# A change to a kernel

A Trainium2 kernel in raw Bass. Each change is traced through the code before it is run; then its result is given, and at the end why.

## The inputs

From the reference program:

~~~python
D_MODEL = 1024
BATCH = 1
SEQ = 512
DEPTH = 2
GRID_W = 64
CTX_LEN = 256
HEAD_DIM = 64
N_Q_HEADS = 8
N_KV_HEADS = 2
Q_GROUP = N_Q_HEADS // N_KV_HEADS
ATTN_W = N_Q_HEADS * HEAD_DIM
KV_W = N_KV_HEADS * HEAD_DIM
POOL_WINDOWS = (2, 4, 8, 16)
N_POOL_GROUPS = len(POOL_WINDOWS)
POOL_W = D_MODEL // 2
POOL_GROUP_W = POOL_W // N_POOL_GROUPS
CONV_W = D_MODEL // 2
CONV_K = 31
N_BRANCHES = 3
Q_END = ATTN_W
K_END = Q_END + KV_W
V_END = K_END + KV_W
P_END = V_END + POOL_W
C_END = P_END + 2 * CONV_W
IN_W = C_END + N_BRANCHES * D_MODEL
D_FF = -(-8 * D_MODEL // (3 * 256)) * 256
Q_BLOCK = 128
ROPE_THETA = 10000.0
EPS = 1e-6
kernel_name = 'hybrid_gqa_pool_conformer_prefix_dit'
_drawn_inputs = setup_inputs
def setup_inputs(seed: int = 0) -> dict:
    key = jax.random.key(seed)
    ks = jax.random.split(key, 32)
    f32 = jnp.float32
    D = D_MODEL
    def nrm(k, shape, scale):
        return jax.random.normal(k, shape, f32) * scale
    return {
        'x': nrm(ks[0], (BATCH, SEQ, D), 1.0),
        'c': nrm(ks[1], (BATCH, D), 1.0),
        'ctx': nrm(ks[2], (BATCH, CTX_LEN, D), 1.0),
        'c_ctx': nrm(ks[3], (D,), 1.0),
        'w_ada': nrm(ks[4], (DEPTH, D, 6 * D), 0.5 * D ** -0.5),
        'b_ada': nrm(ks[5], (DEPTH, 6 * D), 0.01),
        'g_pre1': 1.0 + nrm(ks[6], (DEPTH, D), 0.05),
        'g_post1': 1.0 + nrm(ks[7], (DEPTH, D), 0.05),
        'g_pre2': 1.0 + nrm(ks[8], (DEPTH, D), 0.05),
        'g_post2': 1.0 + nrm(ks[9], (DEPTH, D), 0.05),
        'w_in': nrm(ks[10], (DEPTH, D, IN_W), D ** -0.5),
        'q_norm': 1.0 + nrm(ks[11], (DEPTH, HEAD_DIM), 0.05),
        'k_norm': 1.0 + nrm(ks[12], (DEPTH, HEAD_DIM), 0.05),
        'w_attn_o': nrm(ks[13], (DEPTH, ATTN_W, D), ATTN_W ** -0.5),
        'pool_w': nrm(ks[14], (DEPTH, N_POOL_GROUPS, POOL_GROUP_W, POOL_GROUP_W), POOL_GROUP_W ** -0.5),
        'pool_scale': 1.0 + nrm(ks[15], (DEPTH, POOL_W), 0.05),
        'w_pool_o': nrm(ks[16], (DEPTH, POOL_W, D), POOL_W ** -0.5),
        'conv_dw': nrm(ks[17], (DEPTH, CONV_K, CONV_W), CONV_K ** -0.5),
        'conv_b': nrm(ks[18], (DEPTH, CONV_W), 0.01),
        'conv_ln_g': 1.0 + nrm(ks[19], (DEPTH, CONV_W), 0.05),
        'conv_ln_b': nrm(ks[20], (DEPTH, CONV_W), 0.01),
        'w_conv_o': nrm(ks[21], (DEPTH, CONV_W, D), CONV_W ** -0.5),
        'w_out': nrm(ks[22], (DEPTH, D, D), D ** -0.5),
        'w_ffn_in': nrm(ks[23], (DEPTH, D, 2 * D_FF), D ** -0.5),
        'w_ffn_out': nrm(ks[24], (DEPTH, D_FF, D), D_FF ** -0.5),
    }
def setup_inputs(seed=0):
    import zlib
    import numpy as np
    out = dict(_drawn_inputs(seed))
    spreads = {}
    factors = {'ctx': 4.27,
     'b_ada': 2.752,
     'g_post1': 2.727,
     'g_post2': 2.798,
     'q_norm': 8.0,
     'k_norm': 8.0,
     'pool_scale': 3.311,
     'conv_b': 8.0,
     'conv_ln_g': 4.166,
     'conv_ln_b': 28.013}
    for name, (base, spread) in spreads.items():
        noise = np.random.default_rng([zlib.crc32(name.encode()), seed]).standard_normal(out[name].shape)
        drawn = base * np.exp(spread * noise) if base else spread * noise
        out[name] = __import__('jax').numpy.asarray(drawn.astype(out[name].dtype))
    for name, factor in factors.items():
        out[name] = (out[name] * factor).astype(out[name].dtype)
    return out
~~~

## The kernel

This version passes the check below. Parts that the changes do not touch are left out, as marked.

~~~python
from contextlib import ExitStack, contextmanager
import numpy as np
import concourse.bass as bass
from concourse import mybir
F32 = mybir.dt.float32
F32R = mybir.dt.float32r
ACT = mybir.ActivationFunctionType
ALU = mybir.AluOpType
AX = mybir.AxisListType
P = 128
D = 1024
KT = D // P
CTX, LAT = 256, 512
T = CTX + LAT
LAYERS = 2
HD = 64
HEADS = 8
# ... lines 18 to 28 left out
ADA = 48
# ... lines 30 to 48 left out
V_QN, V_KN, V_PS, V_DW = 80, 81, 82, 86
V_CB = V_DW + BR * TAPS
V_LG, V_LB = V_CB + BR, V_CB + 2 * BR
# ... lines 52 to 71 left out
def build(nc, io, known):
# ... lines 73 to 79 left out
        def up(self, *name):
            self.n += 1
            if name:
                assert name not in noted, name
                noted[name] = (self.name, self.n, self.key)
            return self.sem, 1
# ... lines 86 to 117 left out
    with ctx:
        def sb(name, shape, dt=F32):
            return ctx.enter_context(nc.sbuf_tensor(name, [P] + shape, dt))
        def overlay(name, size, *layouts):
# ... lines 122 to 126 left out
            sb(name, [size // 4])
# ... lines 128 to 141 left out
        (qs, kk, vh, vl, pr, o_raw, pad1, oh, ol, yph, ypl, dh, dl, pad2, ych, ycl, mh, midh, midl,
         ns) = overlay(
            "region_m", 2 * half,
            [("q_split", [HEADS, T], F32R), ("k_split", [2 * KV, T], F32R), ("v_h", [6, P], F32R),
             ("v_l", [6, P], F32R), ("probs", [2, T], F32)],
            [("o_raw", [BR, 2 * T], F32)],
# ... lines 148 to 152 left out
            [("mid_h", [KT, T], F32R), ("mid_l", [KT, T], F32R)],
            [("norm_tmp", [7, T], F32)])
        hh, hl = sb("h_h", [KT, T], F32R), sb("h_l", [KT, T], F32R)
        raw = sb("w_raw", [RAW, KT * P])
        wh, wl = sb("w_h", [RING, KT * P], F32R), sb("w_l", [RING, KT * P], F32R)
        ada_raw = sb("ada_raw", [2, KT * P])
        t1, t2, t3 = (sb(n, [800]) for n in ("t1", "t2", "t3"))
        const = sb("const", [NC])
        vec = sb("vec", [LAYERS, NV])
        cvec, silu_c = sb("cvec", [KT, 2]), sb("silu_c", [KT, 2])
# ... lines 163 to 169 stand in the diff
        A = [psf[:, 0:1024], psf[:, 1024:2048]]
        B = psf[:, 2048:3072]
        O = psf[:, 3072:3584]
        DD = psf[:, 3584:4096]
        OD = psf[:, 3072:4096]
        def token_sum(kind, c, n):
            c += 2048 if kind in ("post1", "post2", "conv") else 3072
            return psf[:, c:c + n]
        ident, ones = const[:, C_ID:C_ID + P], const[:, C_ONE:C_ONE + P]
        blk, rot = const[:, C_BLK:C_BLK + P], const[:, C_ROT:C_ROT + P]
# ... lines 180 to 194 left out
        act_out = Tally("act_out")
        dve_tmp = Tally("dve_tmp")
        dve_lo = Tally("dve_lo")
        dve_out = Tally("dve_out")
        pool_norm = Tally("pool_norm")
        dve_tap = Tally("dve_tap")
        def lo_of(ly):
            return 0 if ly == 0 else CTX
        def chunks(lo):
            return ([(0, CTX, 1)] if lo == 0 else []) + [(CTX, T, 0)]
        def at(w, c0, c1):
            return w[:, 256 + c0:256 + c1]
# ... lines 207 to 213 stand in the diff
        def first_tile(n):
            return n // 2 + ADA_PE * (n % 2)
        def value_steps(us):
# ... lines 217 to 231 stand in the diff
        def norm_tile(n):
            return ns[:, (2, 3, 6)[n % 3]]
        block = ctx.enter_context(nc.Block())
        @block.sync
        def _(sp):
            eng_name[id(sp)] = "sp"
            total = LAYERS * SLABS
            def load(s, blocks, i=None):
                if s >= RAW or i is not None:
                    sp.wait_ge(split, s - RAW + 1 if i is None else i * RING + (s - RAW + 1))
# ... lines 242 to 285 left out
        def _(pool):
            eng_name[id(pool)] = "pool"
            def split_slab(s, i=None):
                pool.wait_ge(rounded.sem, s + 1 if i is None else i * RING + (s + 1))
                nc.gpsimd.tensor_tensor(wl[:, s % RING, :], raw[:, s % RAW, :], wh[:, s % RING, :],
                                        ALU.subtract).then_inc(split, 1)
# ... lines 292 to 314 left out
            def lows(ly, st, lo):
                for k in pool_lows:
                    pool.wait_ge(*seen("hh", ly, st, k))
                    nc.gpsimd.tensor_tensor(hl[:, k, lo:T], norm_tile(k)[:, lo:T], hh[:, k, lo:T],
                                            ALU.subtract).then_inc(*pool_norm.up("hl", ly, st, k))
# ... lines 320 to 337 left out
        def _(pe):
# ... lines 339 to 359 left out
            def gemm_pair(outs, slabs, k_ready, cols, i=None):
                n_k, kt = sum(nb for _, _, nb in slabs), 0
                for sa, sb, nb in slabs:
                    pe.wait_ge(split, sb + 1 if i is None else i * RING + (sb + 1))
# ... lines 364 to 386 left out
                    ins = nc.tensor.matmul(at(B if w == "B" else OD, c0, c1), mat, src(c0, c1), start=True, stop=True)
# ... lines 388 to 394 left out
            def head_sums(src, lo, col, per_tile):
                for t in range(lo // P, TT):
                    c = col + t * per_tile
                    ins = nc.tensor.matmul(token_sum("q", c, 2), src[:, t * P:(t + 1) * P],
                                           blk[:, 0:P:HD], start=True, stop=True)
                return ins
            def spread(lo, kind, *name, heads=1):
                take("B", "spread", *name)
                pe.wait_ge(*seen("rs", *name))
                rows = P // heads
                for t in range(lo // P, TT):
                    for h in range(heads):
                        c = TOK[kind] + t * heads + h
                        ins = nc.tensor.matmul(at(B, t * P, (t + 1) * P)[h * rows:(h + 1) * rows],
                                               token_rs[:, c:c + 1].to_broadcast([P, rows]), ident,
# ... lines 410 to 416 left out
            def t_cols(t):
                return lambda c0, c1: t[:, c0:c1]
# ... lines 419 to 425 left out
            for ly in range(LAYERS):
# ... lines 427 to 435 left out
                tiles = ["k", "v", "q0", "q1", "q2", "q3"]
                def finish(n):
                    c = full if n in "kv" else cols
                    if n == "v":
                        take("B", "vt", ly)
                        pe.wait_ge(*seen("vcopy", ly))
                        for k in range(6):
                            ins = nc.tensor.transpose(at(B, k * P, (k + 1) * P), t1[:, k * P:(k + 1) * P], ident)
                        ins.then_inc(*pe_done.up("vt", ly))
                    else:
# ... lines 446 to 448 left out
                        col, per = (TOK["k"], 2) if n == "k" else (TOK["q"] + 2 * int(n[1]), HEADS)
# ... lines 450 to 453 left out
                for n, name in enumerate(tiles):
                    w = n % 2
                    take(w, "gemm", ly, name)
                    if name == "v":
                        s = s0 + S_KV
                        gemm_pair(A, [(s, s + 1, 4), (s + 2, s + 3, 4)], pre_ready, full)
                    elif name != "k":
                        gemm(A[w], [(s0 + S_Q + n - 2, 8)], hh, hl, cols)
                    if n:
                        finish(tiles[n - 1])
                take(0, "cgate", ly, 0)
                gemm(A[0], [(s0 + S_CONV, 8)], hh, hl, cols)
                finish(tiles[-1])
                take(1, "cval", ly, 0)
                gemm(A[1], [(s0 + S_CONV + 1, 8)], hh, hl, cols)
                us = units(ly)
                def scores(u):
                    h, q0, nk, q, nq, b = us[u]
                    take(u % 2, "scores", ly, u)
                    if u == 0:
# ... lines 474 to 491 stand in the diff
                    h, q0, nk, q, nq, b = us[u]
                    if b == 0 and part == 0:
                        take("OD", "pvs", ly)
                        del last_use["OD"]
                    if part == 0:
                        take("O", "pv", ly, b)
                        if b == 0:
                            pe.wait_ge(*seen("tile", ly, "v"))
# ... lines 500 to 509 stand in the diff
                scores(0)
                plan = value_steps(us)
                for u in range(len(us) + 2):
                    if u + 1 < len(us):
                        scores(u + 1)
                    if 1 <= u <= len(us):
                        transposes(u - 1)
                    for step in plan.get(u, ()):
                        values(*step)
                for j in range(1, BR):
                    s = s0 + S_CONV + 2 * j
                    take(0, "cgate", ly, j)
                    gemm(A[0], [(s, 8)], hh, hl, cols)
                    take(1, "cval", ly, j)
                    gemm(A[1], [(s + 1, 8)], hh, hl, cols)
                def branch(b, xh, xl, j, i=None, parity=0, ready=None):
                    s = s0 + (S_P0, S_P1, S_P2)[b] + (2 * j if i is None else 2 * parity)
                    gemm(A[0], [(s, 8)], hh, hl, cols, i)
# ... lines 528 to 531 left out
                    gemm(A[1], [(s + 1, 4)], xh, xl, cols, i, ready)
# ... lines 533 to 545 left out
                for n, (kind, g) in enumerate(POOL_ORDER):
                    s = s0 + S_POOL + n
                    if kind == "u":
                        take(0, "pin", ly, g)
                        gemm(A[0], [(s, 8)], hh, hl, cols)
                    else:
                        take(1, "pout", ly, g)
                        gemm(A[1], [(s, 1)], dh[:].rearrange("p (a t) -> p a t", a=1),
                             dl[:].rearrange("p (a t) -> p a t", a=1), cols,
                             k_ready=lambda k: seen("dl", ly, g))
                for j in range(KT):
                    if j == 2:
                        sums(ones, lambda c0, c1: cacc[:, 0, c0:c1], cols, ("cysum", ly), "cmu", ly)
# ... lines 559 to 569 left out
                for j in range(KT):
                    take(j % 2, "out", ly, j)
                    gemm(A[j % 2], [(s0 + S_OUT + j, 8)], mh, ml, cols,
# ... lines 573 to 582 left out
                for g, nf in enumerate(GROUPS):
                    s = s0 + FF_IN[g]
                    def ff_in(i, ready=None):
                        if ready:
                            for name in ("ffa", "ffb"):
                                pe.wait_ge(*seen("free", name, ly, g, 1, i=i, back=1))
                            gemm_pair(A, [(s, s + 1, 8)], ready, cols, i)
                        for c in range(1 if ready else 0, 2):
                            pe.wait_ge(*seen("free", "ffa", ly, g, 1 - c, i=i, back=1 - c))
                            gemm(A[0], [(s + 2 * c, 8)], hh, hl, cols, i)
                            pe.wait_ge(*seen("free", "ffb", ly, g, 1 - c, i=i, back=1 - c))
                            gemm(A[1], [(s + 2 * c + 1, 8)], hh, hl, cols, i)
# ... lines 595 to 611 left out
        def _(act):
# ... lines 613 to 645 left out
            def root(kind, n, *name, scale=1.0):
                act.wait_ge(*seen("var", *name))
                buf = token_rs[:, TOK[kind]:TOK[kind] + n]
                nc.scalar.activation(buf, buf, ACT.Sqrt, scale=scale).then_inc(*act_tmp.up("rs", *name))
            def h_high(ly, st, lo, shift):
                for k in range(KT):
                    act.wait_ge(*seen("t", ly, st, k))
                    t = norm_tile(k)
                    for c0, c1, s in chunks(lo):
                        ins = nc.scalar.activation(t[:, c0:c1] if k in pool_lows else hh[:, k, c0:c1], t[:, c0:c1],
                                                   ACT.Identity, bias=mod[:, ly, shift + k, s:s + 1])
# ... lines 657 to 668 left out
            nc.scalar.activation(silu_c[:], cvec[:], ACT.Tanh, scale=0.5).then_inc(*act_tmp.up("ctanh"))
            act.wait_ge(c_row_loaded, 16)
            for n in range(2):
                nc.scalar.activation(psf[:, 1024 * n:1024 * (n + 1)], c_row[:, n, :], ACT.Tanh, scale=0.5).then_inc(
                    *act_tmp.up("c_tanh", n))
            for ly in range(LAYERS):
# ... lines 675 to 684 left out
                for n, name in enumerate(["k", "v", "q0", "q1", "q2", "q3"]):
                    w, l0 = A[n % 2], (0 if name in "kv" else lo)
# ... lines 687 to 689 left out
                    if name == "v":
                        nc.scalar.activation(t1[:, 0:T], at(w, 0, T), ACT.Copy).then_inc(
                            *act_out.up("free", "gemm", ly, name))
                        noted[("vcopy", ly)] = noted[("free", "gemm", ly, name)]
                        act.wait_ge(*seen("vt", ly))
                        nc.scalar.activation(vh[:].rearrange("p a b -> p (a b)"), at(B, 0, T),
                                             ACT.Copy).then_inc(*act_hi.up("vh", ly))
                    else:
# ... lines 698 to 700 left out
                        nc.scalar.activation(t2[:, l0:T], at(w, l0, T), ACT.Copy,
                                             scale=vec[:, ly, gcol:gcol + 1]).then_inc(
                            *act_out.up("free", "gemm", ly, name))
# ... lines 704 to 711 left out
                        else:
                            j = int(name[1])
                            for p in range(2):
                                ins = nc.scalar.activation(qs[64 * p:64 * p + 64, 2 * j + p, l0:T],
                                                           t2[64 * p:64 * p + 64, l0:T], ACT.Copy)
                        ins.then_inc(*act_hi.up("hi", ly, name))
                    prev = name
                root("q", HEADS * TT, ly, "q", scale=1.0 / HD)
                result_of(s0 + S_CONV)
                act.wait_ge(*seen("stat", ly, "q3"))
                nc.scalar.activation(t1[:, lo:T], at(A[0], lo, T), ACT.Tanh, scale=0.5).then_inc(
                    *act_out.up("free", "cgate", ly, 0))
                result_of(s0 + S_CONV + 1)
                us = units(ly)
# ... lines 726 to 735 stand in the diff
                    if u < len(us):
                        h, q0, nk, q, nq, b = us[u]
# ... lines 738 to 760 stand in the diff
                        *act_hi.up("oh", ly, j))
                for j in range(1, BR):
                    result_of(s0 + S_CONV + 2 * j)
                    act.wait_ge(*seen("free", "cval", ly, j - 1))
                    nc.scalar.activation(t1[:, lo:T], at(A[0], lo, T), ACT.Tanh, scale=0.5).then_inc(
                        *act_out.up("free", "cgate", ly, j))
                    result_of(s0 + S_CONV + 2 * j + 1)
                def branch_loop(b):
                    s = s0 + (S_P0, S_P2)[b // 2]
                    with repeat(act, KT // 2, ly, "branch", b) as i:
                        for c in range(2):
# ... lines 772 to 774 left out
                            nc.scalar.activation(tt[:, lo:T], at(A[0], lo, T), ACT.Tanh, scale=0.5).then_inc(
                                *act_out.up("free", "gate", ly, b, c))
# ... lines 777 to 785 left out
                for n, (kind, g) in enumerate(POOL_ORDER):
                    result_of(s0 + S_POOL + n)
                    if kind == "u":
                        act.wait_ge(*(seen("dev", ly, g + 1) if g < BR - 1 else seen("pads", ly)))
                        for c0, c1, s in cols:
                            u0 = UC if s else UL
                            ins = nc.scalar.activation(t1[:, u0:u0 + c1 - c0], at(A[0], c0, c1), ACT.Copy)
                        ins.then_inc(*act_out.up("free", "pin", ly, g))
# ... lines 794 to 797 left out
                        for c0, c1, s in cols:
                            u0 = UC if s else UL
                            ins = nc.scalar.activation(dh[:, c0:c1], d[:, u0:u0 + c1 - c0], ACT.Copy)
                        ins.then_inc(*act_hi.up("dh", ly, g))
                    else:
                        nc.scalar.activation(yph[:, g, lo:T], at(A[1], lo, T), ACT.Copy,
                                             scale=vec[:, ly, V_PS + g:V_PS + g + 1]).then_inc(
                            *act_hi.up("yph", ly, g))
                def ln_y():
                    act.wait_ge(*seen("taps", ly))
                    for j in range(BR):
                        for c0, c1, s in cols:
                            src = 0 if s else GL - GC
                            ins = nc.scalar.activation(ct[:, j, c0:c1], cacc[:, j, src:src + c1 - c0],
                                                       ACT.Identity, scale=0.5,
                                                       bias=vec[:, ly, V_CB + j:V_CB + j + 1])
# ... lines 814 to 821 left out
                def ln_act(j):
# ... lines 823 to 825 left out
                    nc.scalar.activation(ct[:, j, lo:T], ct[:, j, lo:T], ACT.Identity,
                                         scale=vec[:, ly, V_LG + j:V_LG + j + 1],
                                         bias=vec[:, ly, V_LB + j:V_LB + j + 1]).then_inc(*act_tmp.up())
                    act.wait_ge(*act_tmp.ago())
                    nc.scalar.activation(cacc[:, 2 + j % 2, lo:T], ct[:, j, lo:T], ACT.Tanh,
                                         scale=0.5).then_inc(*act_tmp.up("cth", ly, j))
                    act.wait_ge(*seen("cm", ly, j))
                    nc.scalar.activation(ych[:, j, lo:T], ct[:, j, lo:T], ACT.Copy, scale=0.5).then_inc(
                        *act_hi.up("ych", ly, j))
                for j in range(KT):
# ... lines 836 to 839 left out
                    nc.scalar.activation(tt[:, lo:T], at(A[0], lo, T), ACT.Tanh, scale=0.5).then_inc(
                        *act_out.up("free", "gate", ly, 1, j))
# ... lines 842 to 852 left out
                def y_out(j, w, scale, st):
                    if j >= 2:
                        act.wait_ge(*seen("yadd", ly, st, j - 2))
                    nc.scalar.activation((t1, t2)[j % 2][:, lo:T], at(w, lo, T), ACT.Square,
                                         scale=scale).then_inc(*act_tmp.up("ysq", ly, st, j))
                    nc.scalar.activation(acc[:, j, lo:T], at(w, lo, T), ACT.Copy, scale=scale).then_inc(
# ... lines 859 to 871 left out
                for g, nf in enumerate(GROUPS):
                    s = s0 + FF_IN[g]
                    with repeat(act, nf // 2, ly, "ffin", g) as i:
                        for c in range(2):
# ... lines 876 to 878 left out
                            nc.scalar.activation(t1[:, lo:T], at(A[0], lo, T), ACT.Tanh, scale=0.5).then_inc(
# ... lines 880 to 885 left out
                    for j in range(KT):
                        result_of(s0 + FF_OUT[g] + j)
                        if g == 0:
                            nc.scalar.activation(acc[:, j, lo:T], at(A[j % 2], lo, T), ACT.Copy).then_inc(
# ... lines 890 to 900 left out
                else:
                    for k in range(KT):
                        act.wait_ge(*seen("x", ly, "post2", k))
                        act.dma_start(io["out"][:, k, :], x[:, k, CTX:T]).then_inc(out_stored, 16)
                    act.wait_ge(out_stored, 16 * KT)
        @block.vector
        def _(dve):
            eng_name[id(dve)] = "dve"
            v = nc.vector
            def link(ins, tally, *name):
                ins.then_inc(*tally.up(*name))
                dve.wait_ge(*tally.ago())
# ... lines 913 to 918 left out
            def normalise(ly, st, lo, which, shift):
# ... lines 920 to 927 left out
                for k in range(KT):
                    if k >= 3:
                        dve.wait_ge(*seen("hl", ly, st, k - 3))
                    for c0, c1, s in chunks(lo):
# ... lines 932 to 935 left out
                        ins.then_inc(*(dve_tmp.up("t", ly, st, k) if s == 0 else dve_tmp.up()))
# ... lines 937 to 940 left out
            def residual(ly, st, lo, which, reload):
                dve.wait_ge(*seen("spread", ly, st))
                for k in range(KT):
                    if k >= 3:
                        dve.wait_ge(*seen("x", ly, st, k - 3))
                    for c0, c1, s in chunks(lo):
# ... lines 947 to 950 left out
                        ins.then_inc(*(dve_tmp.up("rt", ly, st, k) if s == 0 else dve_tmp.up()))
                    if k not in pool_adds:
                        dve.wait_ge(*dve_tmp.ago())
# ... lines 954 to 958 left out
            def modulation(ly, g):
# ... lines 960 to 972 left out
                for s in range(2):
# ... lines 974 to 977 left out
                    else:
                        ins = v.tensor_tensor(gain[:, ly, which, :, s], m[:, :, s], gv, ALU.mult)
                    ins.then_inc(*dve_tmp.up())
                dve.wait_ge(*dve_tmp.ago())
            def ada_dots(k, tile, scratch):
                for s in range(2):
                    link(v.tensor_tensor_reduce(out=scratch, in0=tile, in1=c_row[:, s, :], scale=1.0, scalar=0.0,
                                                op0=ALU.mult, op1=ALU.add,
                                                accum_out=mod[:, k // ADA, k % ADA, s:s + 1]),
# ... lines 987 to 996 left out
            link(v.scalar_tensor_tensor(out=silu_c[:].rearrange("p a b -> p (a b)"),
                                        in0=silu_c[:].rearrange("p a b -> p (a b)"), scalar=1.0,
                                        in1=cvec[:].rearrange("p a b -> p (a b)"), op0=ALU.add, op1=ALU.mult),
                 dve_tmp)
            link(v.tensor_scalar(silu_c[:].rearrange("p a b -> p (a b)"),
                                 silu_c[:].rearrange("p a b -> p (a b)"), 0.5, None, ALU.mult), dve_tmp, "silu")
            for n in range(2):
                dve.wait_ge(*seen("c_tanh", n))
                link(v.scalar_tensor_tensor(out=c_row[:, n, :], in0=psf[:, 1024 * n:1024 * (n + 1)], scalar=1.0,
                                            in1=c_row[:, n, :], op0=ALU.add, op1=ALU.mult), dve_tmp)
                link(v.tensor_scalar(c_row[:, n, :], c_row[:, n, :], 0.5, None, ALU.mult), dve_tmp)
# ... lines 1008 to 1014 left out
            for ly in range(LAYERS):
# ... lines 1016 to 1019 left out
                for n, name in enumerate(["k", "v", "q0", "q1", "q2", "q3"]):
                    l0 = 0 if name in "kv" else lo
                    if name == "v":
                        dve.wait_ge(*seen("vh", ly))
                        v.tensor_tensor(vl[:].rearrange("p a b -> p (a b)"), at(B, 0, T),
                                        vh[:].rearrange("p a b -> p (a b)"), ALU.subtract).then_inc(
# ... lines 1026 to 1029 left out
                    if name == "k":
                        variance("k", 0, 2 * TT, HD, ly, "k")
                    v.tensor_tensor(t3[:, l0:T], at(OD, l0, T), sin[:, l0:T], ALU.mult).then_inc(
                        *dve_out.up("free", "rot", ly, name))
                    link(v.tensor_tensor(t2[:, l0:T], t2[:, l0:T], cos[:, l0:T], ALU.mult), dve_tmp)
                    dve.wait_ge(*dve_out.ago())
                    link(v.tensor_tensor(t2[:, l0:T], t2[:, l0:T], t3[:, l0:T], ALU.add), dve_tmp,
                         *(() if name == "k" else ("roped", ly, name)))
                    if name == "k":
                        dve.wait_ge(*seen("spread", ly, name))
                        link(v.tensor_tensor(t2[:, 0:T], t2[:, 0:T], at(B, 0, T), ALU.mult), dve_tmp,
# ... lines 1041 to 1043 left out
                    for a in range(2):
                        if name == "k":
                            for p in range(2):
                                ins = v.tensor_tensor(kk[64 * p:64 * p + 64, 2 * a + 1, :], t2[64 * a:64 * a + 64, 0:T],
                                                      kk[64 * a:64 * a + 64, 2 * a, :], ALU.subtract)
                                ins.then_inc(*(dve_lo.up("tile", ly, name) if a and p else dve_lo.up()))
                        else:
                            j = int(name[1])
                            ins = v.tensor_tensor(qs[64 - 64 * a:128 - 64 * a, 2 * j + a, l0:T],
                                                  t2[64 * a:64 * a + 64, l0:T],
                                                  qs[64 * a:64 * a + 64, 2 * j + a, l0:T], ALU.subtract)
                            ins.then_inc(*(dve_lo.up("tile", ly, name) if a else dve_lo.up()))
                noted[("stat", ly, "q")] = noted[("stat", ly, "q3")]
                t0 = lo // P
                variance("q", t0 * HEADS, (TT - t0) * HEADS, HD, ly, "q")
                dve.wait_ge(*seen("free", "cgate", ly, 0))
                dve.wait_ge(used, s0 + S_CONV + 2)
                v.scalar_tensor_tensor(out=t3[:, lo:T], in0=t1[:, lo:T], scalar=1.0, in1=at(A[1], lo, T),
                                       op0=ALU.add, op1=ALU.mult).then_inc(*dve_out.up("free", "cval", ly, 0))
                us = units(ly)
# ... lines 1064 to 1090 stand in the diff
                    v.tensor_tensor(ol[:, j, lo:T], o_raw[:, j, lo:T], oh[:, j, lo:T], ALU.subtract).then_inc(
                        *dve_lo.up("ol", ly, j))
                a0 = 0 if lo == 0 else GL - HALF
                for p0, p1 in ([(0, GC)] if lo == 0 else []) + [(GL - HALF, GL), (GL + LAT, GW)]:
                    v.memset(cg[:, :, p0:p1], 0.0).then_inc(*dve_tmp.up())
                dve.wait_ge(*dve_tmp.ago())
                def tap(j, t, shift):
                    w = vec[:, ly, bass.ds(V_DW + j * TAPS + t, 1)]
                    src = cg[:, j, bass.ds(shift + a0, CW - a0)]
                    return v.scalar_tensor_tensor(out=cacc[:, j, a0:CW], in0=src, scalar=w,
                                                  in1=cacc[:, j, a0:CW], op0=ALU.mult, op1=ALU.add)
                FIRST = TAPS - 5 * (KT // 2)
                for j in range(BR):
# ... lines 1104 to 1106 left out
                    for c0, c1, s in cols:
                        g0 = GC if s else GL
                        if j == 0:
                            v.tensor_copy(cg[:, j, g0:g0 + c1 - c0], t3[:, c0:c1]).then_inc(*dve_out.up())
                            continue
                        ins = v.scalar_tensor_tensor(out=cg[:, j, g0:g0 + c1 - c0], in0=t1[:, c0:c1], scalar=1.0,
                                                     in1=at(A[1], c0, c1), op0=ALU.add, op1=ALU.mult)
                        ins.then_inc(*(dve_out.up() if s else dve_out.up("free", "cval", ly, j)))
                    dve.wait_ge(*dve_out.ago())
                    link(v.tensor_scalar(cacc[:, j, a0:CW], cg[:, j, a0:CW], vec[:, ly, V_DW + j * TAPS:V_DW + j * TAPS + 1],
                                         None, ALU.mult), dve_tap)
                    for t in range(1, FIRST):
                        link(tap(j, t, t), dve_tap)
                def merge(b, c, i):
# ... lines 1121 to 1127 left out
                    if b == 0:
                        v.scalar_tensor_tensor(out=dst, in0=tt[:, lo:T], scalar=1.0, in1=at(A[1], lo, T),
                                               op0=ALU.add, op1=ALU.mult).then_inc(*dve_out.up(*name))
                        return
                    link(v.scalar_tensor_tensor(out=t2[:, lo:T], in0=tt[:, lo:T], scalar=1.0, in1=at(A[1], lo, T),
                                                op0=ALU.add, op1=ALU.mult), dve_out, *name)
                    link(v.tensor_tensor(dst, dst, t2[:, lo:T], ALU.add), dve_tmp,
                         *(("macc", ly, c) if b == 2 else ()))
                    if b == 2:
                        dve.wait_ge(*seen("mh", ly, c, i=i))
                        f = bass.ds(i * 2 + c, 1)
                        v.tensor_tensor(ml[:, f, lo:T].rearrange("p a t -> p (a t)"), dst,
                                        mh[:, f, lo:T].rearrange("p a t -> p (a t)"), ALU.subtract).then_inc(
# ... lines 1141 to 1151 left out
                link(v.memset(t1[:, UC + CTX:UL], 0.0), dve_tmp, "taps", ly)
                if lo == 0:
                    v.memset(t1[:, 0:UC], 0.0).then_inc(*dve_tmp.up())
                link(v.memset(t1[:, UL + LAT:UW], 0.0), dve_tmp, "pads", ly)
                b0 = 0 if lo == 0 else UL - 8
                for n, (kind, g) in enumerate(POOL_ORDER):
                    if kind == "w":
                        dve.wait_ge(*seen("yph", ly, g))
                        v.scalar_tensor_tensor(out=ypl[:, g, lo:T], in0=at(A[1], lo, T),
                                               scalar=vec[:, ly, V_PS + g:V_PS + g + 1], in1=yph[:, g, lo:T],
                                               op0=ALU.mult, op1=ALU.subtract).then_inc(
# ... lines 1163 to 1166 left out
                    link(v.tensor_tensor(t2[:, b0 + 1:UW], t1[:, b0:UW - 1], t1[:, b0 + 1:UW], ALU.add), dve_tmp)
                    src, e = t2, 1
                    for m in range(g):
# ... lines 1170 to 1172 left out
                        link(v.tensor_tensor(dst[:, b0 + e:UW - e + 1], src[:, b0 + e - sh:UW - e + 1 - sh],
                                             src[:, b0 + e + sh:UW - e + 1 + sh], ALU.add), dve_tmp)
                        src = dst
                    for c0, c1, s in cols:
                        u0 = UC if s else UL
                        for off, ecol in ((u0, 0), (u0 + c1 - c0 - 8, 8)):
                            e0 = C_EDGE + 16 * g + ecol
                            v.tensor_tensor(src[:, off:off + 8], src[:, off:off + 8], const[:, e0:e0 + 8],
                                            ALU.mult).then_inc(*dve_tmp.up())
                    dve.wait_ge(*dve_tmp.ago())
# ... lines 1183 to 1199 left out
                def ln_centre():
# ... lines 1201 to 1203 left out
                    for j in range(BR):
                        v.tensor_tensor(cy[j], cy[j], ca[1], ALU.subtract).then_inc(*dve_tmp.up("cc", ly, j))
# ... lines 1206 to 1212 left out
                def ln_scale():
                    dve.wait_ge(*seen("spread", ly, "conv"))
                    for j in range(BR):
                        v.tensor_tensor(cy[j], cy[j], at(B, lo, T), ALU.mult).then_inc(*dve_tmp.up("cn", ly, j))
                    noted[("free", "spread", ly, "conv")] = noted[("cn", ly, BR - 1)]
                def ln_silu(j):
# ... lines 1219 to 1222 left out
                    v.scalar_tensor_tensor(out=ycl[:, j, lo:T], in0=cy[j], scalar=0.5, in1=ych[:, j, lo:T],
                                           op0=ALU.mult, op1=ALU.subtract).then_inc(*dve_lo.up("ycl", ly, j))
# ... lines 1225 to 1257 left out
                for g, nf in enumerate(GROUPS):
                    s = s0 + FF_IN[g]
                    with repeat(dve, nf // 2, ly, "ffin", g) as i:
                        for c in range(2):
# ... lines 1262 to 1271 left out
                            v.tensor_tensor(midl[:, f, lo:T].rearrange("p a t -> p (a t)"), t3[:, lo:T],
                                            midh[:, f, lo:T].rearrange("p a t -> p (a t)"), ALU.subtract).then_inc(
# ... lines 1274 to 1393 left out
~~~

## The check

Each version is built for the chip and then run in the instruction-level simulator with its race detector on. The run must end, and the outputs must be finite and agree with the reference within bounds. A version can fail by a data race, a semaphore race, a deadlock, NaN or inf, wrong values, a read of memory that it has not written, or a refusal by the build. The simulator fills memory that was never written with NaN and refuses most reads of bytes that still belong to an earlier tile. The race detector takes semaphore waits and drains, with what follows from them, as order. Queue order serves between TensorE's matmuls and transposes, except in the row-tile case below; on another engine it does not order a compute instruction's write after an earlier compute instruction's read, whatever the distance. It also counts as data races, when nothing orders them, two engines on one PSUM bank and 32-partition quadrant, reads included; two matmuls from different row tiles of one tiling mode into one bank and quadrant; and two Pool instructions in which different Q7 cores both read or both write the same 16 partitions, the cores being counted from each operand's start partition. A wait on an engine's compute instruction covers its earlier compute instructions. Most reads of SBUF or PSUM bytes last written under another tensor's name are refused, padding included.

## Change 1, to the kernel above

~~~diff
--- before.py
+++ after.py
@@ -163,7 +163,7 @@
         c_row = sb("c_row", [2, D])
         mod = sb("mod", [LAYERS, ADA, 2])
         gain = sb("gain", [LAYERS, 4, KT, 2])
-        ust = sb("unit_stats", [4, 8])
+        ust = sb("unit_stats", [4, 16])
         token_rs = sb("token_rs", [NTOK])
         ps = ctx.enter_context(nc.psum_tensor("ps", [P, 8, 512], F32))
         psf = ps[:].rearrange("p b n -> p (b n)")
@@ -207,7 +207,7 @@
         def units(ly):
             out, b = [], 0
             for h in range(HEADS):
-                for q0, nq, nk in ([(CTX, 4, T)] + ([(0, 2, CTX)] if ly == 0 else [])):
+                for q0, nq, nk in ([(CTX, 4, T)] + ([(0, 1, CTX)] if ly == 0 else [])):
                     out += [(h, q0, nk, q, nq, b) for q in range(nq)]
                     b += 1
             return out
@@ -217,15 +217,28 @@
             todo, out = [], {}
             for u in range(2, len(us) + 2):
                 if us[u - 2][3] == us[u - 2][4] - 1:
-                    parts = 1 if us[u - 2][2] == CTX else 3
+                    parts = 1 if us[u - 2][2] == CTX else 2 if us[-1][2] == CTX else 3
                     todo += [(u - 2, part, parts) for part in range(parts)]
                 n = 1 if u < len(us) + 1 else len(todo)
                 out[u], todo = todo[:n], todo[n:]
             return out
+        def q_tiles(unit):
+            return 2 if unit[2] == CTX else 1
+        def q_width(unit):
+            return unit[4] * q_tiles(unit) * P
         def q_scale(unit):
             h, q0, nk, q, nq, b = unit
             c = TOK["q"] + (q0 // P + q) * HEADS + h
-            return token_rs[:, c:c + 1]
+            return token_rs[:, c:c + HEADS * (q_tiles(unit) - 1) + 1:HEADS]
+        def by_key_tile(ap, unit):
+            if q_tiles(unit) == 1:
+                return ap.rearrange("p (k q) -> p k q", q=P)
+            return ap.rearrange("p (r k q) -> p k r q", k=CTX // P, q=P)
+        def key_rows(ap, unit):
+            h, q0, nk, q, nq, b = unit
+            n = q_tiles(unit) * P
+            out = ap[:, 0:nk // P, q * n:(q + 1) * n]
+            return out if n == P else out.rearrange("p k (r q) -> p k r q", q=P)
         pool_adds, pool_lows = (1, 4), (1, 3, 5)
         def square(k):
             return ns[:, (0, 1, 4, 5)[k % 4]]
@@ -474,18 +487,20 @@
                         pe.wait_ge(*seen("tile", ly, "k"))
                     if q == 0:
                         pe.wait_ge(*seen("tile", ly, f"q{h // 2}"))
-                    ks = [(0, CTX), (CTX, T)] if nk == T else [(0, CTX)]
-                    for part in range(2):
-                        for c0, c1 in ks:
+                    pieces = ([(0, 0, CTX, 0), (0, CTX, T, CTX)] if nk == T else
+                              [(r, 0, CTX, r * CTX) for r in range(2)])
+                    for r, c0, c1, to in pieces:
+                        for part in range(2):
+                            t0 = q0 + (q + r) * P
                             ins = nc.tensor.matmul(
-                                at(A[u % 2], c0, c1), qs[:, h, q0 + q * P:q0 + (q + 1) * P],
+                                at(A[u % 2], to, to + c1 - c0), qs[:, h, t0:t0 + P],
                                 kk[:, 2 * (h // 4) + part, c0:c1], start=(part == 0), stop=(part == 1))
                     ins.then_inc(*pe_done.up("scores", ly, u))
                 def transposes(u):
                     h, q0, nk, q, nq, b = us[u]
                     take("B", "pt", ly, u)
                     pe.wait_ge(*seen("normed", ly, u))
-                    for k in range(nk // P):
+                    for k in range(nk * q_tiles(us[u]) // P):
                         ins = nc.tensor.transpose(at(B, k * P, (k + 1) * P), pr[:, u % 2, k * P:(k + 1) * P], ident)
                     ins.then_inc(*pe_done.up("pt", ly, u))
                 def values(u, part, parts):
@@ -500,10 +515,10 @@
                         pe.wait_ge(*seen("free", "pt", ly, u))
                     ph, pl = ((pt0h, pt0l), (pt1h, pt1l))[b % 2]
                     d0 = HD * (h // 4)
-                    share = nk // P // parts
+                    share, width = nk // P // parts, q_width(us[u])
                     for k in range(part * share, (part + 1) * share):
                         for n, (v, p) in enumerate(((vh, ph), (vh, pl), (vl, ph))):
-                            ins = nc.tensor.matmul(O[0:HD, 0:nq * P], v[:, k, d0:d0 + HD], p[:, k, 0:nq * P],
+                            ins = nc.tensor.matmul(O[0:HD, 0:width], v[:, k, d0:d0 + HD], p[:, k, 0:width],
                                                    start=(k == 0 and n == 0), stop=(k == nk // P - 1 and n == 2))
                     if part == parts - 1:
                         ins.then_inc(*pe_done.up("pv", ly, b))
@@ -726,10 +741,10 @@
                 act.wait_ge(*seen("tile", ly, "q3"))
                 if ly:
                     act.wait_ge(x_stored, 16 * KT)
-                def o_out(b, h, q0, nq):
+                def o_out(b, h, q0, width):
                     act.wait_ge(*seen("pv", ly, b))
                     p = 64 * (h % 2)
-                    nc.scalar.activation(o_raw[p:p + 64, h // 2, q0:q0 + nq * P], O[0:HD, 0:nq * P],
+                    nc.scalar.activation(o_raw[p:p + 64, h // 2, q0:q0 + width], O[0:HD, 0:width],
                                          ACT.Copy).then_inc(*act_out.up("free", "pv", ly, b))
                 plan = value_steps(us)
                 for u in range(len(us) + 3):
@@ -738,23 +753,26 @@
                         act.wait_ge(*seen("negmax", ly, u))
                         if u >= 2:
                             act.wait_ge(*seen("pt", ly, u - 2))
-                        nc.scalar.activation(pr[:, u % 2, 0:nk], at(A[u % 2], 0, nk), ACT.Exp,
-                                             bias=ust[:, 1, u % 8:u % 8 + 1], scale=q_scale(us[u]),
-                                             accum_out=ust[:, 2, u % 8:u % 8 + 1]).then_inc(
-                            *act_out.up("free", "scores", ly, u))
+                        n, c = q_tiles(us[u]), 2 * (u % 8)
+                        for r in range(n):
+                            nc.scalar.activation(pr[:, u % 2, r * nk:(r + 1) * nk],
+                                                 at(A[u % 2], r * nk, (r + 1) * nk), ACT.Exp,
+                                                 bias=ust[:, 1, c + r:c + r + 1], scale=q_scale(us[u])[:, r:r + 1],
+                                                 accum_out=ust[:, 2, c + r:c + r + 1]).then_inc(
+                                *(act_out.up("free", "scores", ly, u) if r == n - 1 else act_out.up()))
                     if 1 <= u <= len(us):
                         h, q0, nk, q, nq, b = us[u - 1]
                         act.wait_ge(*seen("pt", ly, u - 1))
                         if q == 0 and b >= 2:
                             act.wait_ge(*seen("pv", ly, b - 2))
                         ph = (pt0h, pt1h)[b % 2]
-                        nc.scalar.activation(ph[:, 0:nk // P, q * P:(q + 1) * P],
-                                             at(B, 0, nk).rearrange("p (k q) -> p k q", q=P),
+                        nc.scalar.activation(key_rows(ph, us[u - 1]),
+                                             by_key_tile(at(B, 0, nk * q_tiles(us[u - 1])), us[u - 1]),
                                              ACT.Copy).then_inc(*act_hi.up("pth", ly, u - 1))
                     for v, part, parts in plan.get(u - 1, ()):
                         if part == parts - 1:
                             h, q0, nk, q, nq, b = us[v]
-                            o_out(b, h, q0, nq)
+                            o_out(b, h, q0, q_width(us[v]))
                 act.wait_ge(*act_out.ago())
                 for j in range(BR):
                     nc.scalar.activation(oh[:, j, lo:T], o_raw[:, j, lo:T], ACT.Copy).then_inc(
@@ -1064,27 +1082,31 @@
                 for u in range(len(us) + 2):
                     if u < len(us):
                         h, q0, nk, q, nq, b = us[u]
-                        c = u % 8
+                        n, c = q_tiles(us[u]), 2 * (u % 8)
                         dve.wait_ge(*seen("scores", ly, u))
-                        link(v.reduce_max(ust[:, 0, c:c + 1], at(A[u % 2], 0, nk), AX.X), dve_tmp)
+                        link(v.reduce_max(ust[:, 0, c:c + n],
+                                          at(A[u % 2], 0, n * nk).rearrange("p (r k) -> p r k", k=nk), AX.X), dve_tmp)
                         if u == 0:
                             dve.wait_ge(*seen("rs", ly, "q"))
-                        v.tensor_scalar(ust[:, 1, c:c + 1], ust[:, 0, c:c + 1], q_scale(us[u]), -1.0,
-                                        ALU.mult, ALU.mult).then_inc(*dve_tmp.up("negmax", ly, u))
+                        v.scalar_tensor_tensor(out=ust[:, 1, c:c + n], in0=ust[:, 0, c:c + n], scalar=-1.0,
+                                               in1=q_scale(us[u]), op0=ALU.mult, op1=ALU.mult).then_inc(
+                            *dve_tmp.up("negmax", ly, u))
                     if 1 <= u <= len(us):
                         h, q0, nk, q, nq, b = us[u - 1]
-                        c = (u - 1) % 8
+                        n, c = q_tiles(us[u - 1]), 2 * ((u - 1) % 8)
                         dve.wait_ge(*seen("free", "scores", ly, u - 1))
-                        link(v.reciprocal(ust[:, 3, c:c + 1], ust[:, 2, c:c + 1]), dve_tmp)
-                        v.tensor_scalar(pr[:, (u - 1) % 2, 0:nk], pr[:, (u - 1) % 2, 0:nk], ust[:, 3, c:c + 1],
-                                        None, ALU.mult).then_inc(*dve_tmp.up("normed", ly, u - 1))
+                        link(v.reciprocal(ust[:, 3, c:c + n], ust[:, 2, c:c + n]), dve_tmp)
+                        for r in range(n):
+                            p_r = pr[:, (u - 1) % 2, r * nk:(r + 1) * nk]
+                            v.tensor_scalar(p_r, p_r, ust[:, 3, c + r:c + r + 1], None, ALU.mult).then_inc(
+                                *(dve_tmp.up("normed", ly, u - 1) if r == n - 1 else dve_tmp.up()))
                     if u >= 2:
                         h, q0, nk, q, nq, b = us[u - 2]
                         dve.wait_ge(*seen("pth", ly, u - 2))
                         ph, pl = ((pt0h, pt0l), (pt1h, pt1l))[b % 2]
-                        v.tensor_tensor(pl[:, 0:nk // P, q * P:(q + 1) * P],
-                                        at(B, 0, nk).rearrange("p (k q) -> p k q", q=P),
-                                        ph[:, 0:nk // P, q * P:(q + 1) * P], ALU.subtract).then_inc(
+                        v.tensor_tensor(key_rows(pl, us[u - 2]),
+                                        by_key_tile(at(B, 0, nk * q_tiles(us[u - 2])), us[u - 2]),
+                                        key_rows(ph, us[u - 2]), ALU.subtract).then_inc(
                             *dve_lo.up("free", "pt", ly, u - 2))
                 for j in range(BR):
                     dve.wait_ge(*seen("oh", ly, j))
~~~

### Trace

1. Hunks in order.
- `ust` grows from [4, 8] to [4, 16]: 128 bytes per partition more.
- `units`: the context block of layer 0 becomes one unit (`nq` 1) instead of two. Layer 0 has 5 units per head, 40 in all; layer 1 keeps 32. Block numbers `b` are unchanged.
- `value_steps`: latent blocks use 2 parts in layer 0, 3 in layer 1.
- `q_tiles`, `q_width`, `by_key_tile`, `key_rows`: new index helpers; `q_scale` now returns a stepped slice.
- PE: `scores` writes two query tiles into A for a context unit; `transposes` does 4 tiles there; `values` uses `width`.
- ACT: `o_out` takes a width; Exp runs once per query tile; the `pth` copy uses the helpers.
- DVE: `reduce_max` per tile, `negmax` by `scalar_tensor_tensor`, one normalisation per tile, low part by the helpers.

2. Schedule from `value_steps`, layer 0. Units 0..3 are b=0, unit 4 is b=1, units 5..8 are b=2, unit 9 is b=3. At u=5 the list gets (3,0),(3,1) and emits (3,0). At u=6, (4,0) is appended and (3,1) emitted; u=7 emits (4,0); u=8 and 9 emit nothing. u=10 begins again with (8,0). Three steps fit five trips. At u=40 (38,0) is emitted; at u=41 the final `n = len(todo)` emits (38,1) and (39,0). `share` is 6//2 = 3 for latent, 2//1 = 2 for context, so every key tile is covered once. In layer 1 `us[-1][2]` is 768, so 3 parts of 2 as before.

3. Can the tighter schedule lock? Unit 5 (b=2) is copied on ACT trip 6 after waiting for `pv` 0. PE trip 6 runs scores(7), transposes(5), then values(3,1), which raises `pv` 0. scores(7) needs `free scores` 5, from ACT trip 5; transposes(5) needs `normed` 5 (DVE trip 6, before its `pth` 4 wait) and `free pt` 4, which needs `pth` 4 from ACT trip 5. None of these needs the blocked part of ACT trip 6, so no cycle. values(4,0) on PE trip 7 takes O and needs `free pv` 0, issued by `o_out` on ACT trip 7 because `plan.get(6)` holds (3,1). That comes after `pth` 6, whose transposes precede values in PE trip 7. Unit 9 waits for `pv` 1, raised on PE trip 7, long before ACT trip 10. At the end, PE trip 41 waits between (38,1) and (39,0) for `free pv` 14; ACT trip 42 does `o_out(14)` first, then waits for `pv` 15. `range(len(us) + 3)` includes trip 42. The chain ends.

4. Score layout. `at` adds 256. For context, r=0 goes to A columns 256:512, in the first bank; r=1 with `to` = 256 goes to 512:768, in the second. Each two-matmul start/stop group has its own bank, so no `first_mm` clears a live partial sum, which is the PSUM rule the Trainium skill gives. The latent pieces also split at 512; swapping loops puts the two parts of each piece together. Queries `t0 = 0` and `128` cover tokens 0..255.

5. Statistics. c = 2*(u%8) is at most 14, so c+1 = 15 fits 16. `reduce_max` views [P,512] as [P,2,256] and writes two columns; for latent it is [P,1,768] to one. `q_scale` slices c:c+9:8, the columns of tiles 0 and 1 at the same head, matching `(q0 // P + q) * HEADS + h`; for one tile c:c+1:8 is one column. Stepped slices already occur in `blk[:, 0:P:HD]`. The new `scalar_tensor_tensor` gives max * -1 * scale, with equal [P,n] shapes, all SBUF from partition 0, so no different-quadrant input pair arises. Its read of row 0 is behind `link`.

6. Exp writes pr 0:256 and 256:512, each with its own bias, scale column and sum. Could DVE read the first sum early? Only r == n-1 carries `free scores`, and the wait on it covers ACT's earlier instruction. The same holds for PE waiting on `normed` of the second `tensor_scalar`. Reuse of row 2 after eight units: ACT waits for `negmax` u, which on DVE follows the old reciprocal. Rows 0 and 3 on DVE itself are separated by many `dve_tmp.ago()` waits. `pr` is overwritten after `pt` u-2, as printed. An extra unnamed `act_out.up()` moves the tally's count for all later names alike.

7. Transposed layout. `nk * 2 // P` = 4 tiles reach B at columns r*256 + k*128 + q past 256; each 128-wide tile lies inside a bank. `by_key_tile` reads this as (k, r, q) with steps 128, 256, 1. `key_rows` takes [P,2,0:256] and splits to (k, r, q). Both sides are [128,2,2,128], so column r*128+q of key tile k holds query r*128+q. values then reads `p[:, k, 0:256]`, and `o_out` writes 256 columns from q0 = 0, in order.

8. Is a partition axis plus three free axes legal? An operand carries its partitions separately, and the Trainium skill names the tensor-tensor layout as three 3-D patterns. It does not say outright whether those three exclude the partition axis, nor what ACTIVATE's exact layout is; its general 4-D tensor layout leaves room for three element steps. On the SBUF side r and q are contiguous, while the PSUM side needs all three. DVE has one PSUM input, and the partition axis stays leading. A small build risk remains here.

9. Buffers `pt0*`/`pt1*`: ACT waits for `pv` b-2 whenever q == 0, which includes every context unit. That wait covers PE reads; values itself waited for `free pt` of the last unit, so DVE's reads of the high part are covered too. B passes PE to ACT to DVE by `pt`, `pth`, `free pt`; A by `scores`, `negmax`, `free scores`. No two engines meet in a bank.

10. o_raw overlays the query split: layer row j of o_raw begins at the bytes of `qs[:, 2j]`. Does context output or latent output spoil a later score read? `o_out(0)` writes columns 256:768 of the slot; context scores read 0:256 of it, and head 2j+1 uses the next slot. Context output waits for `pv`, behind its own scores on PE. The names read stay right.

11. Parity: five units per head flips u%2 between heads, but `take`, `pr` and A all use the same u%2. The count 40 is even, so A[1] was last used by unit 39; the body of `take` is left out. The SBUF total cannot be formed; growth is 128 bytes.

12. No fault was found. The riskiest new access is the three-free-axis read of B with its `key_rows` partner, whose agreement is closed by `"p (r k q) -> p k r q"`; the next is the single signal for two Exps, closed by `if r == n - 1`. A pass is expected, with an access-pattern refusal as the leading residual risk.

Verdict before the run: it passes the check (chance of passing: 85 in 100).

### Result

The version passed the check.

## Why change 1 passed

A near version deadlocked:

~~~text
DeadlockException: Deadlock detected!
simulate(): machine quiescent with 19 timeline(s) still parked — deadlock:
  core 0 I-12289: parked on SemWait { wait: SyncWait { sync_type: semaphore, id: 129, ant_name: Some("act_hi"), wait_mode: sem_ge_imm, wait_value: Some(20), wait_reg: None }, receive_overhead_ns: 7 }
  core 0 I-15846: parked on SemWait { wait: SyncWait { sync_type: semaphore, id: 123, ant_name: Some("split"), wait_mode: sem_ge_reg, wait_value: None, wait_reg: Some("SP_tmp_111") }, receive_overhead_ns: 0 }
[cut]
~~~

From that version to this one:

~~~diff
--- before.py
+++ after.py
@@ -218,5 +218,5 @@
             for u in range(2, len(us) + 2):
                 if us[u - 2][3] == us[u - 2][4] - 1:
-                    parts = 1 if us[u - 2][2] == CTX else 3
+                    parts = 1 if us[u - 2][2] == CTX else 2 if us[-1][2] == CTX else 3
                     todo += [(u - 2, part, parts) for part in range(parts)]
                 n = 1 if u < len(us) + 1 else len(todo)
~~~

The riskiest place is the turnover of the two `pt` buffers. Layer 0 now has five units per head, so unit 5 already opens block 2. On ACT trip 6 its copy meets `if q == 0 and b >= 2:` and waits for `pv` 0.

The passing kernel chooses 2 parts when `us[-1][2] == CTX`. PE then runs (3,0) on trip 5 and (3,1) on trip 6, which raises `pv` 0. That trip's `transposes(5)` needs `normed` 5, which does not depend on the blocked copy, and `free pt` 4, fed by the copy of ACT trip 5.

With 3 parts the last step, (3,2), falls on PE trip 7, behind `transposes(6)`. Those need B, freed by `free pt` 5, so DVE must first see `pth` 5. ACT issues `pth` 5 only after `pv` 0, which PE has not reached. The code's waits form the cycle PE, DVE, ACT, PE.

The message shows a wait for `act_hi` at 20, likely DVE on `pth` 5; the full tally is not printed. The `split` wait is likely downstream.

Layer 1 keeps 3 parts safely: block 2 begins at unit 8, on ACT trip 9, while (3,2) runs on PE trip 7.

The trace in hindsight. Step 3 decided it: it placed `pv` 0 on PE trip 6 and showed that `transposes(5)` needs no ACT copy later than `pth` 4. Recounting gives the same schedule, including (38,1) and (39,0) at u=41. Step 9 leaves out `b >= 2`, so unit 4, in block 1, does not wait for a `pv`, its block being the first in the layer to use its buffers. Step 8 left the three-free-axis operands open; the build and the simulator accepted them, which settles nothing about a chip. Step 11 rested partly on the left-out body of `take`. The trace did not run the 3-part alternative, where one trip's delay closes the cycle.

To carry over. When a change shortens the runs of units in a software pipeline, recount on which trip each buffer's release is issued, and check that the releasing engine does not first wait for work behind the blocked copy. Enough slots per period is not sufficient: 4 steps fit 5 trips here and still deadlocked.
